# A change to a kernel

A Trainium2 kernel in raw Bass. Each change is traced through the code before it is run; then its result is given, and at the end why.

## The inputs

From the reference program:

~~~python
D_MODEL = 1024
BATCH = 1
SEQ = 512
DEPTH = 2
DEC_BATCH = 8
DEC_SEQ = 1
PAST_LEN = 256
PAGE_SIZE = 128
N_A = DEPTH // 2
N_B = DEPTH - N_A
HEAD_DIM = 64
N_HEADS = D_MODEL // (2 * HEAD_DIM)
QK_DIM = N_HEADS * 2 * HEAD_DIM
V_DIM = N_HEADS * 2 * HEAD_DIM
D_FF = ((8 * D_MODEL // 3 + 255) // 256) * 256
CONV_WIDTH = 31
ROPE_THETA = 10000.0
Q_BLOCK = 128
EPS = 1e-6
LAMBDA_STD = 0.1
kernel_name = "yoco_conformer_diffattn_step"
_drawn_inputs = setup_inputs
def setup_inputs(seed: int = 0) -> dict:
    key = jax.random.key(seed)
    ks = jax.random.split(key, 32)
    n_pages = PAST_LEN // PAGE_SIZE
    n_pool = (DEC_BATCH * n_pages * 5) // 4
    f32 = jnp.float32
    nrm = lambda k, shape, s: jax.random.normal(k, shape, f32) * s
    gain = lambda k, shape: 1.0 + 0.02 * jax.random.normal(k, shape, f32)
    page_table = jax.random.permutation(ks[5], n_pool)[:DEC_BATCH * n_pages]
    page_table = page_table.reshape(DEC_BATCH, n_pages).astype(jnp.int32)
    return {
        "x_prompt": nrm(ks[0], (BATCH, SEQ, D_MODEL), 1.0),
        "x_sample": nrm(ks[1], (DEC_BATCH, DEC_SEQ, D_MODEL), 1.0),
        "state_conv": nrm(ks[2], (N_A, DEC_BATCH, CONV_WIDTH - 1, D_MODEL), 0.5),
        "cache_k": nrm(ks[3], (n_pool, PAGE_SIZE, N_HEADS, 2 * HEAD_DIM), 1.0),
        "cache_v": nrm(ks[4], (n_pool, PAGE_SIZE, N_HEADS, 2 * HEAD_DIM), 1.0),
        "page_table": page_table,
        "norm_ffn": gain(ks[6], (DEPTH, 2, D_MODEL)),
        "ffn_w_in": nrm(ks[7], (DEPTH, 2, D_MODEL, 2 * D_FF), D_MODEL ** -0.5),
        "ffn_w_out": nrm(ks[8], (DEPTH, 2, D_FF, D_MODEL), D_FF ** -0.5),
        "norm_mix": gain(ks[9], (DEPTH, D_MODEL)),
        "conv_w_in": nrm(ks[10], (N_A, D_MODEL, 2 * D_MODEL), D_MODEL ** -0.5),
        "conv_b_in": nrm(ks[11], (N_A, 2 * D_MODEL), 0.02),
        "conv_dw": nrm(ks[12], (N_A, CONV_WIDTH, D_MODEL), CONV_WIDTH ** -0.5),
        "conv_dw_b": nrm(ks[13], (N_A, D_MODEL), 0.02),
        "conv_ln_g": gain(ks[14], (N_A, D_MODEL)),
        "conv_ln_b": nrm(ks[15], (N_A, D_MODEL), 0.02),
        "conv_w_out": nrm(ks[16], (N_A, D_MODEL, D_MODEL), D_MODEL ** -0.5),
        "conv_b_out": nrm(ks[17], (N_A, D_MODEL), 0.02),
        "kv_norm": gain(ks[18], (D_MODEL,)),
        "w_kv": nrm(ks[19], (D_MODEL, QK_DIM + V_DIM), D_MODEL ** -0.5),
        "w_q": nrm(ks[20], (N_B, D_MODEL, QK_DIM), D_MODEL ** -0.5),
        "lambda_q1": nrm(ks[21], (N_B, HEAD_DIM), LAMBDA_STD),
        "lambda_k1": nrm(ks[22], (N_B, HEAD_DIM), LAMBDA_STD),
        "lambda_q2": nrm(ks[23], (N_B, HEAD_DIM), LAMBDA_STD),
        "lambda_k2": nrm(ks[24], (N_B, HEAD_DIM), LAMBDA_STD),
        "subln_g": gain(ks[25], (N_B, 2 * HEAD_DIM)),
        "w_o": nrm(ks[26], (N_B, V_DIM, D_MODEL), V_DIM ** -0.5),
        "norm_final": gain(ks[27], (D_MODEL,)),
    }
def setup_inputs(seed=0):
    import zlib
    import numpy as np
    out = dict(_drawn_inputs(seed))
    spreads = {}
    factors = {'norm_ffn': 3.76,
     'norm_mix': 2.667,
     'conv_b_in': 2.754,
     'conv_ln_g': 3.259,
     'conv_ln_b': 2.867,
     'kv_norm': 2.906,
     'lambda_q1': 4.077,
     'lambda_k1': 6.874,
     'subln_g': 41.346,
     'norm_final': 9.702,
     'conv_b_out': 5.392}
    for name, (base, spread) in spreads.items():
        noise = np.random.default_rng([zlib.crc32(name.encode()), seed]).standard_normal(out[name].shape)
        drawn = base * np.exp(spread * noise) if base else spread * noise
        out[name] = __import__('jax').numpy.asarray(drawn.astype(out[name].dtype))
    for name, factor in factors.items():
        out[name] = (out[name] * factor).astype(out[name].dtype)
    return out
~~~

## The kernel

This version passes the check below. Parts that the changes do not touch are left out, as marked.

~~~python
import math
from contextlib import ExitStack
import numpy as np
import concourse.bass as bass
from concourse import mybir
from concourse.alu_op_type import AluOpType as ALU
F32 = mybir.dt.float32
F32R = mybir.dt.float32r
BF16 = mybir.dt.bfloat16
I32 = mybir.dt.int32
ACT = mybir.ActivationFunctionType
AX = mybir.AxisListType
P = 128
D = 1024
KD = D // P
SEQ = 512
NS = 8
T = SEQ + NS
HALF = T // 2
FF = 2816
KF = FF // P
HEADS = 8
HD = 64
CW = 31
PAST = 256
PAGE = 128
NPG = PAST // PAGE
# ... lines 28 to 33 left out
NEG = -1.0e30
VEC = {}
# ... lines 36 to 41 left out
C_ID, C_ROT, C_MASK, C_PAIR, C_EVEN, C_ODD = 0, P, 2 * P, 3 * P, 3 * P + HD, 3 * P + HD + 1
NCST = C_ODD + 1
# ... lines 44 to 46 left out
    def __init__(self, kind, tiles, chunks, per, weights, j=0):
        self.kind, self.tiles, self.chunks, self.per, self.weights, self.j = kind, tiles, chunks, per, weights, j
# ... lines 49 to 81 left out
def trunk(nc, xT, vec_d, cst_d, rope_d, lam_d, stateT, state, cache_k, cache_v, pages, w_in, w_out, c_in, c_out,
# ... lines 83 to 89 left out
    with ExitStack() as ctx:
        def sb(name, shape, dt=F32):
            return ctx.enter_context(nc.sbuf_tensor(name, shape, dt))
        def sem(name):
            return ctx.enter_context(nc.semaphore(name))
        cursor = [-(-nc.sbuf_base // 32) * 32]
        top = cursor[0]
        def place(name, shape, dt=F32, at=None):
            size = int(np.prod(shape[1:])) * (2 if dt == BF16 else 4)
            if at is None:
                at = cursor[0]
                cursor[0] += -(-size // 32) * 32
            where[name] = (at, at + -(-size // 32) * 32)
            return nc.alloc_sbuf_tensor_at(name, shape, dt, offset=at)
        where = {}
# ... lines 105 to 113 left out
        acc = place("acc", [P, T])
        sq = place("sq", [P, 2, T])
# ... lines 116 to 119 left out
        cst = place("cst", [P, NCST])
# ... lines 121 to 123 left out
        v_s = place("v_s", [P, HEADS, NS])
        neglam = place("neglam", [P, 1])
        pairco = place("pairco", [P, 1])
# ... lines 127 to 133 left out
        mx_s = place("mx_s", [P, 4])
# ... lines 135 to 143 left out
        XG, HH, HL = where["xg_hi"][0], where["h_hi"][0], where["h_lo"][0]
        room = MIX * T * 4
        def over(base, size, items):
            made, at = [], base
            for name, shape in items:
                made.append(place(name, shape, at=at))
                at = where[name][1]
            assert at <= base + size, (items, at - base - size)
            return made
# ... lines 153 to 157 left out
        past, = over(HH + (KF - STATE_TILES) * T * 4, STATE_TILES * T * 4, [("past", [P, KD, CW - 1, NS])])
        weighed, = over(where["sq"][0], 2 * T * 4, [("weighed", [P, CW - 1, NS])])
        k_new, = over(HL, room, [("k_new", [P, KD, T])])
        cs_k, v_tok = over(HH, room, [("cs_k", [P, 2, T]), ("v_tok", [P, KD, SEQ])])
        qT, cs_q, pr = over(HL, room, [("qT", [P, KD, T]), ("cs_q", [P, 2, T]), ("pr", [P, 2, 2, SEQ])])
        kT, at_n, aT, s_dec, p_dec, an_dec = over(HH, room, [
            ("kT", [P, KD, T]), ("at_n", [P, 2, SEQ]), ("aT", [P, 2, SEQ]), ("s_dec", [P, NPG, NS, 2 * HEADS]),
            ("p_dec", [P, PAST + 1]), ("an_dec", [P, NS, HEADS])])
        vT, page = over(XG, 2 * KD * T * 4, [("vT", [P, SEQ // P, D]), ("page", [P, 4, D])])
# ... lines 167 to 177 stand in the diff
        ps_rot = ps_all[:, 6:8, 0:HALF]
        def halves(ap):
            return ap.rearrange("p (a b) -> p a b", a=2)
        raw_full = [sem(f"raw_full{s}") for s in range(4)]
# ... lines 182 to 221 left out
        ln_scaled = sem("ln_scaled")
        ln_done = sem("ln_done")
        dve_self = sem("dve_self")
# ... lines 225 to 232 stand in the diff
        scores_done = sem("scores_done")
        max_done = sem("max_done")
        exp_done = sem("exp_done")
        a_done = sem("a_done")
        aT_done = sem("aT_done")
        aT_copied = sem("aT_copied")
# ... lines 239 to 241 left out
        o_lo_made = sem("o_lo_made")
        kprod_done = sem("kprod_done")
        kred_done = sem("kred_done")
        d_new, d_scores, d_max, d_exp, d_weights = (sem(n) for n in ("d_new", "d_scores", "d_max", "d_exp", "d_weights"))
        d_turned, d_turned_read, d_out, d_squared, d_stat, d_normed = (
            sem(n) for n in ("d_turned", "d_turned_read", "d_out", "d_squared", "d_stat", "d_normed"))
        d_inv, d_spread = sem("d_inv"), sem("d_spread")
        d_cleared, d_av_copied, d_av_turned = sem("d_cleared"), sem("d_av_copied"), sem("d_av_turned")
# ... lines 250 to 259 left out
        def groups(engine, ph, body, first=False, last=False):
# ... lines 261 to 282 left out
        def col(name, i):
            at = VEC[name] + i
            return vec[:, at:at + 1] if isinstance(at, int) else vec[:, bass.ds(at, 1)]
        def at(tensor, m):
# ... lines 287 to 294 left out
        MID_DVE = 10
        EARLY = 5
        Q0 = KIND["q"][0].unit0
# ... lines 298 to 309 stand in the diff
        def _(sp):
            def load_chunk(ph, g, c):
                n = ph.chunk0 + 4 * g + c
                if not (isinstance(n, int) and n < 4):
                    wait_then_address(sp, weights_ready, n - 3)
                dst = raw[:, c, 0:ph.tiles * P].rearrange("p (k c) -> p k c", c=P)
                sp.dma_start(dst, ph.weights(g, c)).then_inc(raw_full[c], 16)
            def page_of(i, cache):
                pg = sp.value_load(pages_s[0:1, i:i + 1], min_val=0, max_val=NPOOL - 1)
                return cache[bass.ds(pg, 1), :, :].rearrange("a t f -> (a t) f")
            def load_page(i):
                if i >= len(K_SLOTS):
                    sp.wait_ge(kprod_done, i - len(K_SLOTS) + 1)
                s = i % len(K_SLOTS)
                sp.dma_start(K_SLOTS[s], page_of(i, cache_k)).then_inc(k_page_full[s], 16)
            def load_q(b):
                if b >= 2:
# ... lines 327 to 338 stand in the diff
            for i in range(len(x_in)):
                k = slice(i * KD // len(x_in), (i + 1) * KD // len(x_in))
                sp.dma_start(x[:, k, :], xT[:, k, :]).then_inc(x_in[i], 16)
            load_chunk(first_chunk, 0, 1)
            sp.dma_start(cst[:, :], cst_d).then_inc(inputs, 16)
            sp.dma_start(lam_row[0:1, :, :], lam_d).then_inc(inputs, 16)
            sp.dma_start(pages_s[0:1, :], pages).then_inc(inputs, 16)
            load_chunk(first_chunk, 0, 2)
            load_chunk(first_chunk, 0, 3)
            sp.dma_start(past[:, :, :, :], stateT).then_inc(in_state, 16)
            for ph in phases:
                if ph.kind == "o":
                    for c in range(4):
                        load_chunk(ph, 0, c)
                    sp.wait_ge(chunk_used, ph.chunk0)
                    sp.wait_ge(rope_done, 2 * KD)
                    for i in range(NS * NPG):
                        load_page(i)
                        if i == 1:
# ... lines 358 to 364 stand in the diff
                elif ph.kind == "conv_in":
                    for g in range(ph.groups):
                        for c in range(4):
                            load_chunk(ph, g, c)
                else:
                    groups(sp, ph, lambda g: [load_chunk(ph, g, c) for c in range(4)
                                              if not (ph is first_chunk and isinstance(g, int))], first=ph is first_chunk)
            sp.wait_ge(kv_out, N_KV_OUT)
            sp.wait_ge(out_done, N_OUT)
        @block.tensor
        def _(pe):
            def chunk(ph, g, c, between=(), tiles=None, halves=(0, 1)):
# ... lines 377 to 379 left out
                slot = c % 2 if ph.per == 1 else c // 2
# ... lines 381 to 384 left out
                for k in tiles or range(ph.tiles):
# ... lines 386 to 398 left out
                    for i, (w, m) in enumerate(((w_hi, hi), (w_hi, lo), (w_lo, hi))):
                        for s in halves:
                            mm = nc.tensor.matmul(unit[slot][:, s, :], w[:, c % 2, k * P:(k + 1) * P],
                                                  m[:, s * HALF:(s + 1) * HALF], start=kk == 0 and i == 0,
                                                  stop=kk == ph.per * ph.tiles - 1 and i == 2)
                if halves[-1] == 1:
                    mm.then_inc(chunk_used, 1)
            def mean(m, src, out):
                for s in range(2):
                    mm = nc.tensor.matmul(out[:, s, :], ones_d[:, :], src[:, s * HALF:(s + 1) * HALF],
                                          start=m == 0, stop=m == KD - 1)
                return mm
            def tap_products(m):
# ... lines 412 to 415 left out
                for i in range(n):
                    if i % PE_TAPS == 0:
                        pe.wait_ge(diag_made, PE_TAPS * m + min(i + PE_TAPS, n))
                    mm = nc.tensor.matmul(ps_all[:, 4 + m % 2, :], diagonal(m, i), glu[:, m % 2, v + i:v + i + SEQ],
                                          start=i == 0, stop=i == n - 1)
                mm.then_inc(pe_tapped, 1)
# ... lines 422 to 424 left out
            def layer_norm(made):
                tap_products(KD - 1)
                for m in range(KD - 3, KD):
                    mm = conv_mean(m)
                mm.then_inc(mean_done, 1)
                pe.wait_ge(rstd_made, made)
                for m in range(KD):
                    pe.wait_ge(squared, 2 * KD + m + 1)
                    mm = mean(m, sq[:, m % 2, :], ps_stat)
                    if m < KD - 1:
                        mm.then_inc(sq_used, 1)
                mm.then_inc(var_done, 1)
            def variance(sums, free):
# ... lines 438 to 442 left out
                for s in range(2):
                    mm = nc.tensor.matmul(ps_stat[:, s, :], ones_d[:, :], acc[:, s * HALF:(s + 1) * HALF], start=True, stop=True)
                mm.then_inc(var_done, 1)
            def turn_v(m):
# ... lines 447 to 451 left out
                for t in range(SEQ // P):
                    mm = nc.tensor.transpose(ps_all[:, 6, t * P:(t + 1) * P], t_gate[:, m % 2, t * P:(t + 1) * P],
                                             cst[:, C_ID:C_ID + P])
                mm.then_inc(v_turned, 1)
            def scores(s):
                h, t = divmod(s, SEQ // P)
                keys = (t + 1) * P
                if s >= 2:
                    pe.wait_ge(exp_done, s - 1)
                for c in range(2):
                    rows = slice(c * HD, (c + 1) * HD)
                    nc.tensor.matmul(ps_all[:, 2 * (s % 2) + c, 0:keys], qT[rows, h, t * P:(t + 1) * P],
                                     kT[rows, h, 0:keys], start=True, stop=False)
                for c in range(2):
                    mm = nc.tensor.matmul(ps_all[:, 2 * (s % 2) + c, keys - P:keys], ident_b[:, :], mask_b[:, :],
                                          start=False, stop=True)
# ... lines 468 to 477 stand in the diff
                h, t = divmod(s, SEQ // P)
                pe.wait_ge(aT_copied, s + 1)
                if s:
                    pe.wait_ge(o_taken, s)
                for k in range(t + 1):
                    mm = nc.tensor.matmul(ps_all[:, 6, t * P:(t + 1) * P], aT[:, s % 2, k * P:(k + 1) * P],
                                          vT[:, k, h * P:(h + 1) * P], start=k == 0, stop=k == t)
                mm.then_inc(o_done, 1)
            def turn_o(h):
                pe.wait_ge(o_normed, h + 1)
                if h:
                    pe.wait_ge(o_lo_made, h)
                for t in range(SEQ // P):
                    mm = nc.tensor.transpose(ps_all[:, 7, t * P:(t + 1) * P], o_raw[h % 2][:, t, :], cst[:, C_ID:C_ID + P])
                mm.then_inc(o_turned, 1)
            def turn_q():
                for h in range(HEADS):
# ... lines 495 to 527 stand in the diff
                turn_q()
                pe.wait_ge(drained, Q0 + KD)
                pe.wait_ge(in_kt, 16)
                pe.wait_ge(mask_made, 2)
# ... lines 532 to 534 left out
                for s in range(STEPS + 4):
                    if s + 2 < STEPS:
                        scores(s + 2)
                    if s < STEPS:
                        turn_a(s)
                    if 1 <= s <= STEPS:
                        if s == 1:
                            pe.wait_ge(in_vt, 16)
# ... lines 543 to 564 stand in the diff
                                 ).then_inc(d_stat, 1)
                o = KIND["o"][0]
                chunk(o, 0, 0, tiles=range(KD // 2), halves=(0,))
                pe.wait_ge(d_inv, 2)
                nc.tensor.matmul(ps_all[:, 4, 0:HD], inv[0:HD, 0:1].broadcast_to([HD, P]), cst[0:HD, C_ID:C_ID + HD],
                                 start=True, stop=True).then_inc(d_spread, 1)
                chunk(o, 0, 0, tiles=range(KD // 2, KD), halves=(0,))
                chunk(o, 0, 1, halves=(0,))
# ... lines 573 to 616 left out
        def _(act):
            def round_hi(ph, g, c):
# ... lines 619 to 623 left out
                nc.scalar.activation(w_hi[:, c % 2, 0:w], raw[:, c, 0:w], ACT.Copy).then_inc(hi_made, 1)
# ... lines 625 to 695 left out
            def conv_in(ph):
# ... lines 697 to 734 left out
                for m in range(KD):
                    act.wait_ge(ln_scaled, m + 1)
                    nc.scalar.activation(t_act[:, m % 2, :], t_gate[:, m % 2, :], ACT.Silu, scale=col("ln_g", m),
                                         bias=col("ln_b", m)).then_inc(ln_done, 1)
                    act.wait_ge(ln_done, m + 1)
                    nc.scalar.activation(h_hi[:, MIX + m, :], t_act[:, m % 2, :], ACT.Copy).then_inc(h_hi_made, 1)
            def swap(r, u):
                act.wait_ge(drained, u + 1)
                for b in range(4):
                    to, of = b * (HD // 2), (b ^ 1) * (HD // 2)
                    act.dma_start(t_out[to:to + HD // 2, r % 2, :], t_gate[of:of + HD // 2, r % 2, :]).then_inc(swapped[r % 2], 16)
# ... lines 746 to 759 left out
            def store_v(m):
                act.wait_ge(v_turned, m + 1)
                nc.scalar.activation(v_tok[:, m, :], ps_all[:, 6, :], ACT.Copy).then_inc(v_copied, 1)
# ... lines 763 to 765 left out
            def v(ph):
# ... lines 767 to 776 left out
                act.dma_start(vs_d, v_s[:, :, :]).then_inc(kv_out, 16)
            def attention():
                def exps(s):
                    keys = (s % 4 + 1) * P
# ... lines 781 to 783 left out
                    for c in range(2):
                        e = nc.scalar.activation(pr[:, s % 2, c, 0:keys], ps_all[:, 2 * (s % 2) + c, 0:keys], ACT.Exp,
                                                 bias=nmx[:, s % 2, c:c + 1],
                                                 accum_out=lsum[:, s // 4 % 2, s % 4, c:c + 1])
                    e.then_inc(exp_done, 1)
                act.wait_ge(q_turned, 1)
                nc.scalar.activation(kprod[0:NS, :].rearrange("p (a c) -> p a c", a=2), ps_all[0:NS, 4:6, :], ACT.Copy
# ... lines 791 to 794 left out
                for s in range(STEPS + 5):
                    if s + 1 < STEPS:
                        exps(s + 1)
# ... lines 798 to 809 stand in the diff
                        o_t = ps_all[:, 6, t * P:(t + 1) * P]
                        nc.scalar.activation(junk[:, :], o_t, ACT.Square, accum_out=ssq[:, h % 2, t:t + 1])
                        nc.scalar.activation(o_raw[h % 2][:, t, :], o_t, ACT.Copy).then_inc(o_taken, 1)
                    h, t = divmod(s - 8, 4)
                    if t == 0 and 0 <= h < HEADS:
# ... lines 815 to 823 stand in the diff
                                     ACT.Copy, scale=sub_g[:, 0:1]).then_inc(o_hi_made, 1)
            for ph in phases:
                if fresh(ph) and ph is not phases[0]:
# ... lines 827 to 844 left out
        def _(dve):
            links = [0]
            def link(instruction):
                links[0] += 1
                instruction.then_inc(dve_self, 1)
                dve.wait_ge(dve_self, links[0])
# ... lines 851 to 857 left out
            def ahead(ph, g, c):
                to = coming(ph, g, c)
# ... lines 860 to 865 left out
            def rms():
                step = 2 * made[0]
# ... lines 868 to 871 left out
                dve.wait_ge(newton, step + 1)
                nc.vector.scalar_tensor_tensor(acc[:, :], acc[:, :], -0.5, rstd[:, :], ALU.mult, ALU.mult).then_inc(newton, 1)
                dve.wait_ge(newton, step + 2)
                nc.vector.scalar_tensor_tensor(rstd[:, :], acc[:, :], 1.5, rstd[:, :], ALU.add, ALU.mult).then_inc(rstd_made, 1)
# ... lines 876 to 883 left out
            for m in range(1, KD):
# ... lines 885 to 887 left out
                nc.vector.tensor_tensor(acc[:, :], acc[:, :], sq[:, m % 2, :], ALU.add).then_inc(summed, 2 if m == 1 else 1)
# ... lines 889 to 982 left out
            def conv_in(ph):
# ... lines 984 to 1022 left out
                for m in range(KD):
                    nc.vector.tensor_tensor(t_gate[:, m % 2, :], conv[:, m, :], rstd[:, :], ALU.mult).then_inc(ln_scaled, 1)
# ... lines 1025 to 1027 left out
            def rotary(ph):
                r0 = 0 if ph.kind == "k" else KD
                cs = cs_k if ph.kind == "k" else cs_q
                def sine(r):
                    dve.wait_ge(swapped[r % 2], 64 * (r // 2 + 1))
                    nc.vector.tensor_tensor(t_out[:, r % 2, :], t_out[:, r % 2, :], cs[:, 1, :], ALU.mult).then_inc(sin_done, 1)
                for g in range(ph.groups):
                    for c in range(4):
# ... lines 1036 to 1039 left out
                        if ph.kind == "q":
                            nc.vector.scalar_tensor_tensor(halves(t_gate[:, r % 2, :]), unit[c % 2], SCALE, halves(rstd[:, :]),
                                                           ALU.mult, ALU.mult).then_inc(drained, 1)
# ... lines 1043 to 1066 left out
            def attention():
                def maxima(s):
                    keys = (s % 4 + 1) * P
                    dve.wait_ge(scores_done, s + 1)
                    nc.vector.tensor_reduce(nmx[:, s % 2, :], ps_all[:, 2 * (s % 2):2 * (s % 2) + 2, 0:keys], AX.X, ALU.max,
                                            negate=True).then_inc(max_done, 1)
                def combine(s):
                    e, keys = s % 2, (s % 4 + 1) * P
                    dve.wait_ge(exp_done, s + 1)
                    both = lsum[:, s // 4 % 2, s % 4, :]
                    link(nc.vector.reciprocal(coef[:, e:e + 1], both[:, 1:2]))
                    link(nc.vector.scalar_tensor_tensor(coef[:, e:e + 1], coef[:, e:e + 1], neglam[:, 0:1], both[:, 0:1], ALU.mult, ALU.mult))
                    if s >= 2:
                        dve.wait_ge(aT_done, s - 1)
# ... lines 1081 to 1109 stand in the diff
                    if s < STEPS:
                        combine(s)
                    if s + 2 < STEPS:
                        maxima(s + 2)
                    h, t = divmod(s - 5, 4)
                    if t == 0 and 0 <= h < HEADS:
                        l0 = lsum[:, h % 2, :, 0]
                        link(nc.vector.scalar_tensor_tensor(var[:, 0:SEQ // P], l0, EPS, l0, ALU.mult, ALU.mult))
                        dve.wait_ge(o_taken, SEQ // P * (h + 1))
                        nc.vector.scalar_tensor_tensor(var[:, 0:SEQ // P], ssq[:, h % 2, :], 1.0 / P, var[:, 0:SEQ // P],
                                                       ALU.mult, ALU.add).then_inc(o_var, 1)
                    h, t = divmod(s - 8, 4)
                    if t == 0 and 0 <= h < HEADS:
# ... lines 1123 to 1136 stand in the diff
                        dve.wait_ge(k_page_full[i % len(K_SLOTS)], 16 * (i // len(K_SLOTS) + 1))
                        if g == 0:
                            dve.wait_ge(qb_full[b % 2], 16 * (b // 2 + 1))
                        nc.vector.tensor_tensor(kprod[:, :], K_SLOTS[i % len(K_SLOTS)], qb[:, b % 2, :], ALU.mult
                                                ).then_inc(kprod_done, 1)
                        dve.wait_ge(kprod_done, i + 1)
# ... lines 1143 to 1151 stand in the diff
                dve.wait_ge(d_spread, 1)
                nc.vector.tensor_tensor(dec_n[:, :], ps_all[:, 4, 0:HD], dec_o[:, :], ALU.mult).then_inc(d_normed, 1)
                dve.wait_ge(o_hi_made, HEADS + 1)
                nc.vector.scalar_tensor_tensor(h_lo[:, MIX:KF, SEQ:T], dec_n[:, :].rearrange("p (h b) -> p h b", h=HEADS),
                                               sub_g[:, 0:1], h_hi[:, MIX:KF, SEQ:T], ALU.mult, ALU.subtract).then_inc(o_lo_made, 1)
# ... lines 1157 to 1178 left out
        def _(pool):
            nc.gpsimd.memset(ones_d[:, :], 1.0 / D).then_inc(const_done, 1)
# ... lines 1181 to 1198 left out
            def up(ph):
                def body(g):
                    for q in range(2):
                        p = ph.pair0 + 2 * g + q
                        pool.wait_ge(act_done, p + 1)
                        nc.gpsimd.tensor_tensor(t_gate[:, q, :], t_act[:, q, :], rstd[:, :], ALU.mult).then_inc(act_scaled, 1)
# ... lines 1205 to 1217 left out
            def rotary(ph):
                r0, u0 = (0, K0) if ph.kind == "k" else (KD, Q0)
                cs, out = (cs_k, k_new) if ph.kind == "k" else (cs_q, qT)
                def both(r):
                    pool.wait_ge(sin_done, r + 1)
                    pool.wait_ge(cos_done, r + 1)
                    nc.gpsimd.tensor_tensor(out[:, r - r0, :], t_act[:, r % 2, :], t_out[:, r % 2, :], ALU.add
                                            ).then_inc(rope_done, 1)
                pool.wait_ge(in_rope[ph.kind == "q"], 16)
                for r in range(r0, r0 + KD):
                    pool.wait_ge(drained, u0 + r - r0 + 1)
                    nc.gpsimd.tensor_tensor(t_act[:, r % 2, :], t_gate[:, r % 2, :], cs[:, 0, :], ALU.mult).then_inc(cos_done, 1)
                    if r > r0:
                        both(r - 1)
# ... lines 1232 to 1237 stand in the diff
                    power(SEQ // P).then_inc(o_inv, 1)
                    pool.wait_ge(o_inv, h + 1)
                    nc.gpsimd.tensor_tensor(o_raw[h % 2], o_raw[h % 2], inv[:, 0:SEQ // P].unsqueeze(2).broadcast_to([P, SEQ // P, P]),
# ... lines 1241 to 1248 stand in the diff
                power(1, HD).then_inc(d_inv, 1)
            def power(n, rows=P):
                return nc.gpsimd.tensor_tensor(inv[0:rows, 0:n], var[0:rows, 0:n], minus_half[0:rows, 0:n], ALU.pow)
            for ph in phases:
# ... lines 1253 to 1261 left out
                elif ph.kind == "v":
                    for m in range(KD):
                        pool.wait_ge(drained, V0 + m + 1)
                        nc.gpsimd.tensor_copy(v_s[:, m, :], t_gate[:, m % 2, SEQ:T]).then_inc(vs_copied, 1)
                else:
                    add_squares()
def kernel(**inputs):
# ... lines 1269 to 1274 left out
    rows = np.concatenate([a[n].reshape(-1, P) for n in (
# ... lines 1276 to 1279 left out
    cst = np.concatenate([np.eye(P, dtype=f32), rot, np.where(i[None, :] > i[:, None], NEG, 0.0).astype(f32),
# ... lines 1281 to 1310 left out
    y, k, v_s, tail = tokens(r["y"]), tokens(r["k_new_out"]), tokens(r["v_new_s"]), tokens(r["conv_tail"])
# ... lines 1312 to 1316 left out
~~~

## The check

Each version is built for the chip and then run in the instruction-level simulator with its race detector on. The run must end, and the outputs must be finite and agree with the reference within bounds. A version can fail by a data race, a semaphore race, a deadlock, NaN or inf, wrong values, a read of memory that it has not written, or a refusal by the build. The simulator fills memory that was never written with NaN and refuses most reads of bytes that still belong to an earlier tile.

## Change 1, to the kernel above

~~~diff
--- before.py
+++ after.py
@@ -167,11 +167,13 @@
         page_4, = over(where["cs_q"][0], 2 * T * 4, [("page_4", [P, D])])
         tg0 = where["t_gate"][0]
         qb, kprod = over(tg0, 6 * T * 4, [("qb", [P, 2, D]), ("kprod", [P, D])])
-        av, = over(XG, SEQ // P * D * 4, [("av", [P, D])])
-        at_dec, own, dec_o, dec_sq, dec_n, fold, z_dec = over(tg0 + D * 4, 2 * D * 4, [("at_dec", [P, NPG, NS, HD + HEADS])] + [
-            (n, [P, HD]) for n in ("own", "dec_o", "dec_sq", "dec_n", "fold")] + [("z_dec", [P, NS, HEADS, 2])])
-        K_SLOTS = [page[:, i, :] for i in range(4)] + [page_4[:, :]]
-        V_SLOTS = K_SLOTS + [qb[:, 0, :]]
+        av, = over(XG, SEQ // P * D * 4, [("av", [P, SEQ])])
+        own, dec_o, dec_sq, dec_n, z_dec = over(where["sq"][0], T * 4, [
+            (n, [P, HD]) for n in ("own", "dec_o", "dec_sq", "dec_n")] + [("z_dec", [P, NS, HEADS, 2])])
+        at_dec = [place("at_dec0", [P, NS * HD], at=where["acc"][0]), place("at_dec1", [P, NS * HD], at=where["sq"][0] + T * 4)]
+        K_SLOTS = [page[:, i, :] for i in range(3)]
+        V_ALL = K_SLOTS + [page[:, 3, :], page_4[:, :]]
+        BATCH = NS // 2
         ps_all = ctx.enter_context(nc.psum_tensor("ps_all", [P, 8, 512], F32))
         unit = [ps_all[:, 2 * s:2 * s + 2, 0:HALF] for s in range(2)]
         ps_stat = ps_all[:, 4:6, 0:HALF]
@@ -225,8 +227,8 @@
         in_kt, in_vt = sem("in_kt"), sem("in_vt")
         vec_in = sem("vec_in")
         x_in = [sem(f"x_in{i}") for i in range(4)]
-        k_page_full = [sem(f"k_page_full{s}") for s in range(5)]
-        v_page_full = [sem(f"v_page_full{s}") for s in range(6)]
+        k_page_full = [sem(f"k_page_full{s}") for s in range(3)]
+        v_page_full = [sem(f"v_page_full{i}") for i in range(NS * NPG)]
         q_turned, q_copied, q_stored = sem("q_turned"), sem("q_copied"), sem("q_stored")
         qb_full = [sem(f"qb_full{s}") for s in range(2)]
         v_page_used = sem("v_page_used")
@@ -298,12 +300,21 @@
         K0 = KIND["k"][0].unit0
         V0 = KIND["v"][0].unit0
         STEPS = HEADS * (SEQ // P)
-        SCORES_AT = NS * NPG + 8
-        TURN_AT = SCORES_AT + 4
+        SCORES_AT = (BATCH * NPG + 4, NS * NPG + 4)
+        TURN_AT = tuple(s + 2 for s in SCORES_AT)
+        V_AT = {17: 0, 19: 1, 21: 2, 23: 3, 25: 4, 27: 5, 29: 6, 31: 7}
         def shares(m):
             return LAST_TAPS if isinstance(m, int) and m == KD - 1 else (DVE_TAPS, PE_TAPS)
         def diagonal(m, i):
             return diag[:, (m + i // PE_TAPS) % 2 if isinstance(m, int) else m, i % PE_TAPS, :]
+        def v_slot(i):
+            n = BATCH * NPG
+            if i < n:
+                return len(K_SLOTS) + i % 2, (i - 2 if i >= 2 else None)
+            j = (i - n) % len(V_ALL)
+            if i - n >= len(V_ALL):
+                return j, i - len(V_ALL)
+            return j, (n - 2 + j - len(K_SLOTS) if j >= len(K_SLOTS) else None)
         def fresh(ph):
             return ph.kind in ("up", "conv_in", "k", "q") and not (ph.kind == "up" and ph.j == 2)
         @block.sync
@@ -327,12 +338,12 @@
                     sp.wait_ge(kprod_done, NPG * (b - 1))
                 sp.dma_start(qb[:, b % 2, :], q_dram[b:b + 1, :].broadcast_to([P, D])).then_inc(qb_full[b % 2], 16)
             def load_v_page(i):
-                if i == 0:
+                slot, before = v_slot(i)
+                if slot < len(K_SLOTS) and before is None:
                     sp.wait_ge(kprod_done, NS * NPG)
-                if i >= len(V_SLOTS):
-                    sp.wait_ge(v_page_used, i - len(V_SLOTS) + 1)
-                s = i % len(V_SLOTS)
-                sp.dma_start(V_SLOTS[s], page_of(i, cache_v)).then_inc(v_page_full[s], 16)
+                if before is not None:
+                    sp.wait_ge(v_page_used, NPG * (before // NPG + 1))
+                sp.dma_start(V_ALL[slot], page_of(i, cache_v)).then_inc(v_page_full[i], 16)
             first_chunk = phases[0]
             sp.dma_start(vec[:, :], vec_d).then_inc(vec_in, 16)
             load_chunk(first_chunk, 0, 0)
@@ -358,7 +369,10 @@
                             sp.wait_ge(q_stored, 16)
                         if i % NPG == 1:
                             load_q(i // NPG)
-                    for i in range(NS * NPG):
+                        if i == 3:
+                            load_v_page(0)
+                            load_v_page(1)
+                    for i in range(2, NS * NPG):
                         load_v_page(i)
                     for c in range(4):
                         load_chunk(ph, 1, c)
@@ -468,10 +482,10 @@
                 mm.then_inc(scores_done, 1)
             def turn_a(s):
                 pe.wait_ge(a_done, s + 1)
-                if s >= 2:
-                    pe.wait_ge(aT_copied, s - 1)
+                if s:
+                    pe.wait_ge(aT_copied, s)
                 for k in range(s % (SEQ // P) + 1):
-                    mm = nc.tensor.transpose(ps_all[:, 4 + s % 2, k * P:(k + 1) * P],
+                    mm = nc.tensor.transpose(ps_all[:, 4, k * P:(k + 1) * P],
                                              at_n[:, s % 2, k * P:(k + 1) * P], cst[:, C_ID:C_ID + P])
                 mm.then_inc(aT_done, 1)
             def values(s):
@@ -495,33 +509,32 @@
                     mm = nc.tensor.transpose(ps_all[0:NS, 4 + h // 4, h % 4 * P:(h % 4 + 1) * P], qT[:, h, SEQ:T],
                                              cst[:, C_ID:C_ID + P])
                 mm.then_inc(q_turned, 1)
-            def sample_scores():
-                pe.wait_ge(o_lo_made, (SCORES_AT - 7) // 4 + 1)
-                pe.wait_ge(kred_done, NS * NPG)
-                pe.wait_ge(d_new, 3)
+            def sample_scores(n):
+                rows, mine = slice(n * HD, (n + 1) * HD), slice(n * BATCH, (n + 1) * BATCH)
+                pe.wait_ge(o_lo_made, (SCORES_AT[n] - 8) // 4 + 1)
+                pe.wait_ge(kred_done, BATCH * NPG * (n + 1))
                 for g in range(NPG):
-                    nc.tensor.transpose(ps_all[:, 7, g * P:(g + 1) * P], s_dec[:, g].rearrange("p b j -> p (b j)"),
-                                        cst[:, C_ID:C_ID + P])
-                nc.tensor.matmul(ps_all[:, 7, PAST:PAST + 1], z_dec[:, :, :, :].rearrange("p b h c -> p (b h c)"),
+                    nc.tensor.matmul(ps_all[rows, 7, g * P:(g + 1) * P], s_dec[:, g, mine].rearrange("p b j -> p (b j)"),
+                                     cst[:, C_ID:C_ID + P], start=True, stop=True)
+                nc.tensor.matmul(ps_all[rows, 7, PAST:PAST + 1], z_dec[:, mine].rearrange("p b h c -> p (b h c)"),
                                  ones_d[:, 0:1], start=True, stop=True).then_inc(d_scores, 1)
-            def turn_samples():
-                pe.wait_ge(o_lo_made, (TURN_AT - 7) // 4 + 1)
-                pe.wait_ge(d_weights, 1)
+            def turn_samples(n):
+                rows, half = slice(n * HD, (n + 1) * HD), HD // 2
+                pe.wait_ge(d_weights, n + 1)
                 for g in range(NPG):
-                    nc.tensor.matmul(ps_all[:, 7, g * HD:(g + 1) * HD], p_dec[:, g * P:(g + 1) * P],
-                                     cst[:, C_PAIR:C_PAIR + HD], start=True, stop=True)
-                nc.tensor.matmul(ps_all[:, 7, 2 * HD:3 * HD], p_dec[:, PAST:PAST + 1].broadcast_to([P, P]),
-                                 cst[:, C_PAIR:C_PAIR + HD], start=True, stop=True).then_inc(d_turned, 1)
+                    nc.tensor.matmul(ps_all[:, 7, g * HD:g * HD + half], p_dec[rows, g * P:(g + 1) * P],
+                                     cst[rows, C_PAIR + n * half:C_PAIR + (n + 1) * half], start=True, stop=True)
+                nc.tensor.matmul(ps_all[:, 7, 2 * HD:2 * HD + half], p_dec[rows, PAST:PAST + 1].broadcast_to([HD, P]),
+                                 cst[rows, C_PAIR + n * half:C_PAIR + (n + 1) * half], start=True, stop=True).then_inc(d_turned, 1)
             def sample_values(b):
+                pe.wait_ge(d_turned_read, b // BATCH + 1)
                 for g in range(NPG):
-                    i = NPG * b + g
-                    pe.wait_ge(v_page_full[i % len(V_SLOTS)], 16 * (i // len(V_SLOTS) + 1))
-                for c in range(2):
-                    for g in range(NPG):
-                        weights = at_dec[:, g].rearrange("p b c -> p (b c)")[:, b * HD:(b + 1) * HD]
-                        mm = nc.tensor.matmul(ps_all[g * HD:(g + 1) * HD, 2 + c, :], weights,
-                                              V_SLOTS[(NPG * b + g) % len(V_SLOTS)][:, c * SEQ:(c + 1) * SEQ],
-                                              start=b == 0, stop=b == NS - 1)
+                    pe.wait_ge(v_page_full[NPG * b + g], 16)
+                for g in range(NPG):
+                    for c in range(2):
+                        mm = nc.tensor.matmul(ps_all[c * HD:(c + 1) * HD, 5, :], at_dec[g][:, b * HD:(b + 1) * HD],
+                                              V_ALL[v_slot(NPG * b + g)[0]][:, c * SEQ:(c + 1) * SEQ],
+                                              start=b == 0 and g == 0, stop=b == NS - 1 and g == NPG - 1)
                 mm.then_inc(v_page_used, NPG)
             def attention():
                 pe.wait_ge(rope_done, 2 * KD)
@@ -543,22 +556,23 @@
                         values(s - 1)
                     h, t = divmod(s - 7, 4)
                     if t == 0 and 0 <= h < HEADS:
-                        if SCORES_AT < s <= SCORES_AT + 4:
-                            pe.wait_ge(d_exp, 1)
-                        if TURN_AT < s <= TURN_AT + 4:
-                            pe.wait_ge(d_turned_read, 1)
+                        for n in range(2):
+                            if TURN_AT[n] < s <= TURN_AT[n] + 4:
+                                pe.wait_ge(d_turned_read, n + 1)
                         turn_o(h)
-                    if s == SCORES_AT:
-                        sample_scores()
-                    if s == TURN_AT:
-                        turn_samples()
-                    if s >= STEPS:
-                        for b in range(*((0, 2), (2, 4), (4, 6), (6, NS))[s - STEPS]):
-                            sample_values(b)
-                pe.wait_ge(d_av_copied, 2)
+                    if s in SCORES_AT:
+                        pe.wait_ge(d_new, 3)
+                        sample_scores(SCORES_AT.index(s))
+                    if s in TURN_AT:
+                        turn_samples(TURN_AT.index(s))
+                    if s in V_AT:
+                        sample_values(V_AT[s])
+                pe.wait_ge(d_av_copied, 1)
                 for h in range(HEADS):
-                    mm = nc.tensor.matmul(ps_all[:, 6, h * NS:(h + 1) * NS], av[:, h * P:(h + 1) * P],
-                                          fold[:, h:HD:HEADS], start=True, stop=True)
+                    at_f, c = h % 4 * P, h // 4
+                    rows = slice(c * HD, (c + 1) * HD)
+                    mm = nc.tensor.matmul(ps_all[:, 6, h * NS:(h + 1) * NS], av[rows, at_f:at_f + P],
+                                          cst[rows, C_ID + c * HD + h:C_ID + (c + 1) * HD:HEADS], start=True, stop=True)
                 mm.then_inc(d_av_turned, 1)
                 pe.wait_ge(d_squared, 1)
                 nc.tensor.matmul(ps_all[0:HD, 4, 0:1], dec_sq[:, :], ones_d[:, 0:1], start=True, stop=True
@@ -798,12 +812,14 @@
                     if s < STEPS:
                         keys = (s % 4 + 1) * P
                         act.wait_ge(aT_done, s + 1)
-                        nc.scalar.activation(aT[:, s % 2, 0:keys], ps_all[:, 4 + s % 2, 0:keys], ACT.Copy
+                        nc.scalar.activation(aT[:, s % 2, 0:keys], ps_all[:, 4, 0:keys], ACT.Copy
                                              ).then_inc(aT_copied, 1)
-                    if s == SCORES_AT + 1:
-                        act.wait_ge(d_max, 1)
-                        nc.scalar.activation(p_dec[:, :], ps_all[:, 7, 0:PAST + 1], ACT.Exp, bias=mx_s[:, 1:2],
-                                             accum_out=mx_s[:, 2:3]).then_inc(d_exp, 1)
+                    if s - 1 in SCORES_AT:
+                        n = SCORES_AT.index(s - 1)
+                        rows = slice(n * HD, (n + 1) * HD)
+                        act.wait_ge(d_max, n + 1)
+                        nc.scalar.activation(p_dec[rows, :], ps_all[rows, 7, 0:PAST + 1], ACT.Exp, bias=mx_s[rows, 1:2],
+                                             accum_out=mx_s[rows, 2:3]).then_inc(d_exp, 1)
                     if 1 <= s <= STEPS:
                         h, t = divmod(s - 1, 4)
                         act.wait_ge(o_done, s)
@@ -815,9 +831,7 @@
                         act.wait_ge(o_turned, h + 1)
                         nc.scalar.activation(h_hi[:, MIX + h, 0:SEQ], ps_all[:, 7, :], ACT.Copy, scale=sub_g[:, 0:1]
                                              ).then_inc(o_hi_made, 1)
-                act.wait_ge(v_page_used, NS * NPG)
-                nc.scalar.activation(av[:, SEQ:D], ps_all[:, 3, :], ACT.Copy).then_inc(d_av_copied, 1)
-                act.wait_ge(d_out, 2)
+                act.wait_ge(d_out, 1)
                 nc.scalar.activation(dec_sq[:, :], dec_o[:, :], ACT.Square).then_inc(d_squared, 1)
                 act.wait_ge(d_normed, 1)
                 nc.scalar.activation(h_hi[:, MIX:KF, SEQ:T], dec_n[:, :].rearrange("p (h b) -> p h b", h=HEADS),
@@ -1081,29 +1095,36 @@
                     nc.vector.scalar_tensor_tensor(at_n[:, e, 0:keys], pr[:, e, 1, 0:keys], coef[:, e:e + 1], pr[:, e, 0, 0:keys],
                                                    ALU.mult, ALU.add).then_inc(a_done, 1)
                 def own_scores():
-                    nc.vector.tensor_tensor(fold[:, :], cst[:, C_ID:C_ID + HD], cst[:, C_ID + HD:C_ID + P], ALU.add)
                     nc.vector.memset(z_dec[:, :, :, :], 0.0).then_inc(d_new, 1)
                     dve.wait_ge(d_new, 1)
                     for c in range(2):
                         rows = slice(c * HD, (c + 1) * HD)
                         nc.vector.scalar_tensor_tensor(z_dec[rows, :, :, c].rearrange("p b h -> p h b"), qT[rows, :, SEQ:T], float(D),
                                                        kT[rows, :, SEQ:T], ALU.mult, ALU.mult).then_inc(d_new, 1)
-                def sample_maxima():
-                    dve.wait_ge(d_scores, 1)
-                    nc.vector.tensor_reduce(mx_s[:, 1:2], ps_all[:, 7, 0:PAST + 1], AX.X, ALU.max, negate=True).then_inc(d_max, 1)
-                def sample_weights():
-                    dve.wait_ge(d_exp, 1)
-                    link(nc.vector.reciprocal(mx_s[:, 3:4], mx_s[:, 2:3]))
-                    link(nc.vector.tensor_tensor(mx_s[:, 0:1], mx_s[:, 3:4], pairco[:, :], ALU.mult))
-                    nc.vector.tensor_scalar(p_dec[:, :], p_dec[:, :], mx_s[:, 0:1], None, ALU.mult).then_inc(d_weights, 1)
-                def take_weights():
-                    dve.wait_ge(d_turned, 1)
-                    dve.wait_ge(d_cleared, 1)
-                    link(nc.vector.tensor_copy(an_dec[:, :, :], ps_all[:, 7, 2 * HD:3 * HD].rearrange("p (b h) -> p b h", b=NS)))
-                    nc.vector.tensor_copy(at_dec[:, :, :, 0:HEADS], ps_all[:, 7, 0:2 * HD].rearrange("p (g b h) -> p g b h", g=NPG, b=NS)
-                                          ).then_inc(d_turned_read, 1)
-                    nc.vector.tensor_tensor(own[:, :].rearrange("p (h b) -> p h b", h=HEADS), an_dec[:, :, :].rearrange("p b h -> p h b"),
-                                            v_s[:, :, :], ALU.mult).then_inc(d_out, 1)
+                def sample_maxima(n):
+                    rows = slice(n * HD, (n + 1) * HD)
+                    dve.wait_ge(d_scores, n + 1)
+                    nc.vector.tensor_reduce(mx_s[rows, 1:2], ps_all[rows, 7, 0:PAST + 1], AX.X, ALU.max, negate=True).then_inc(d_max, 1)
+                def sample_weights(n):
+                    rows = slice(n * HD, (n + 1) * HD)
+                    dve.wait_ge(d_exp, n + 1)
+                    link(nc.vector.reciprocal(mx_s[rows, 3:4], mx_s[rows, 2:3]))
+                    link(nc.vector.tensor_tensor(mx_s[rows, 0:1], mx_s[rows, 3:4], pairco[rows, :], ALU.mult))
+                    nc.vector.tensor_scalar(p_dec[rows, :], p_dec[rows, :], mx_s[rows, 0:1], None, ALU.mult).then_inc(d_weights, 1)
+                def take_weights(n):
+                    mine = slice(n * BATCH, (n + 1) * BATCH)
+                    dve.wait_ge(d_turned, n + 1)
+                    dve.wait_ge(d_cleared, 2)
+                    half, step = HD // 2, HD + HEADS
+                    for g in range(NPG):
+                        first = (n * BATCH * step - n * HD, n * HD)
+                        to = at_dec[g][:, first[0]:first[0] + BATCH * step].rearrange("p (b c) -> p b c", c=step)
+                        nc.vector.tensor_copy(to[:, :, first[1]:first[1] + HEADS],
+                                              ps_all[:, 7, g * HD:g * HD + half].rearrange("p (b h) -> p b h", b=BATCH))
+                    link(nc.vector.tensor_copy(an_dec[:, mine, :], ps_all[:, 7, 2 * HD:2 * HD + half].rearrange("p (b h) -> p b h", b=BATCH)))
+                    nc.vector.tensor_tensor(own[:, :].rearrange("p (h b) -> p h b", h=HEADS)[:, :, mine],
+                                            an_dec[:, mine, :].rearrange("p b h -> p h b"), v_s[:, :, mine], ALU.mult
+                                            ).then_inc(d_turned_read, 1)
                 maxima(0)
                 maxima(1)
                 for s in range(STEPS + 6):
@@ -1123,14 +1144,14 @@
                         dve.wait_ge(o_hi_made, h + 1)
                         nc.vector.scalar_tensor_tensor(h_lo[:, MIX + h, 0:SEQ], ps_all[:, 7, :], sub_g[:, 0:1], h_hi[:, MIX + h, 0:SEQ],
                                                        ALU.mult, ALU.subtract).then_inc(o_lo_made, 1)
-                    if s == 4 + NS * NPG:
+                    if s == 3:
                         own_scores()
-                    if s == SCORES_AT + 1:
-                        sample_maxima()
-                    if s == SCORES_AT + 2:
-                        sample_weights()
-                    if s == TURN_AT + 1:
-                        take_weights()
+                    if s - 1 in SCORES_AT:
+                        sample_maxima(SCORES_AT.index(s - 1))
+                    if s - 2 in SCORES_AT:
+                        sample_weights(SCORES_AT.index(s - 2))
+                    if s - 2 in TURN_AT:
+                        take_weights(TURN_AT.index(s - 2))
                     if 4 <= s < 4 + NS * NPG:
                         i = s - 4
                         b, g = divmod(i, NPG)
@@ -1143,9 +1164,9 @@
                         nc.vector.tensor_reduce(s_dec[:, g, b, :], kprod[:, :].rearrange("p (j d) -> p j d", d=HD), AX.X,
                                                 ALU.add).then_inc(kred_done, 1)
                 dve.wait_ge(v_page_used, NS * NPG)
-                nc.vector.tensor_copy(av[:, 0:SEQ], ps_all[:, 2, :]).then_inc(d_av_copied, 1)
+                nc.vector.tensor_copy(av[:, :], ps_all[:, 5, :]).then_inc(d_av_copied, 1)
                 dve.wait_ge(d_av_turned, 1)
-                dve.wait_ge(d_out, 1)
+                dve.wait_ge(d_turned_read, 2)
                 nc.vector.tensor_tensor(dec_o[:, :], ps_all[:, 6, 0:HD], own[:, :], ALU.add).then_inc(d_out, 1)
                 dve.wait_ge(d_stat, 1)
                 nc.vector.tensor_scalar(var[0:HD, 0:1], ps_all[0:HD, 4, 0:1], D / P, EPS, ALU.mult, ALU.add).then_inc(d_inv, 1)
@@ -1232,6 +1253,8 @@
                 both(r0 + KD - 1)
             def attention():
                 pool.wait_ge(chunk_used, KIND["o"][0].chunk0)
+                for g in range(NPG):
+                    nc.gpsimd.memset(at_dec[g][:, :], 0.0).then_inc(d_cleared, 1)
                 pool.dma_start(vT[:, :, :], v_d.rearrange("(t p) f -> p t f", p=P)).then_inc(in_vt, 16)
                 def head_power(h):
                     pool.wait_ge(o_var, h + 1)
@@ -1241,8 +1264,6 @@
                                             ALU.mult).then_inc(o_normed, 1)
                 for h in range(NS * NPG // 4):
                     head_power(h)
-                pool.wait_ge(kred_done, NS * NPG)
-                nc.gpsimd.memset(at_dec[:, :, :, :], 0.0).then_inc(d_cleared, 1)
                 for h in range(NS * NPG // 4, HEADS):
                     head_power(h)
                 pool.wait_ge(d_inv, 1)
~~~

### Trace

1. The hunks, in order.
- Placement: `av` shrinks to [P, 512]; `own`, `dec_o`, `dec_sq`, `dec_n`, `z_dec` move to the first half of `sq`; `at_dec` becomes two [P, 512] buffers on `acc` and the second half of `sq`; K slots fall to 3; `V_ALL` has 5.
- Semaphores: `k_page_full` has 3, `v_page_full` has 16.
- Constants: `SCORES_AT`, `TURN_AT`, `V_AT`, `v_slot`.
- Sync queue: `load_v_page` takes slots from `v_slot`; V pages 0 and 1 go out inside the K loop.
- PE: `turn_a` uses bank 4 only; `sample_scores(n)` and `turn_samples(n)` use bank 7; `sample_values` uses bank 5; the loop schedule and the final selection into bank 6 change.
- ACT: copies of `aT`, the sample exp per half, no second `av` copy.
- DVE: `own_scores`, `sample_maxima`, `sample_weights`, `take_weights` by halves at new steps; one `av` copy.
- Pool: the clear of `at_dec` moves to the start of attention.

2. Sizes. T = 520, so T*4 = 2080 bytes. The four [P, 64] tensors take 1024 bytes and `z_dec` 512, 1536 in all. `at_dec1` starts at 2080 in `sq` and takes 2048, ending at 4128 of 4160. `at_dec0` takes 2048 of the 2080 in `acc`. Nothing overlaps.

3. Does the early Pool memset overtake the q phase's use of `acc` or `sq`? Pool first waits `chunk_used` up to the o phase. The q drain shown reads `rstd`, and its last units reuse banks drained after `rstd` was made. PE's bank-reuse waits are in lines left out, so this rests on them, with no visible fault.

4. V slots, with n = 8. Pages 0 to 7 alternate over slots 3 and 4, page i replacing i-2. Pages 8, 9, 10 take slots 0, 1, 2 after `kprod_done` 16. Page 11 takes slot 3 and waits for `v_page_used` 2*(6//2+1) = 8; page 12 takes slot 4 and also waits 8; page 13 replaces 8 and waits 10; page 15 replaces 10 and waits 12. Each value is reached by the batch that read the old page: b=3 brings 8, b=4 brings 10, b=5 brings 12. Every page has its own semaphore, waited at 16, so no foreign increment meets a wait.

5. K slots. Page i >= 3 waits `kprod_done` i-2, the product of page i-3, and DVE waits 16*(i//3+1). Page 15 needs `kprod_done` 13, made at DVE s=16. V page 2 comes after it on the sync queue and is wanted by PE at s=19. That order is satisfiable on its own.

6. Weight layout. For n=0 the view starts at 0 with step 72 and writes columns 72b+h. For n=1 it starts at 4*72-64 = 224, covers 288 columns to 512, and writes at 64 within each group, giving 288+72b'+h. `sample_values(b)` reads columns 64b to 64b+63, where the weights sit at 8b+h. The final selection takes rows c*64+8b+h. The values come out right.

7. The single bank 4 in `turn_a`. `turn_a(s)` waits `aT_copied` s, raised by ACT's iteration s-1. `values(s-1)` already demanded that count in the same iteration, so the wait closes.

8. Step numbers: BATCH = 4, NPG = 2, so `SCORES_AT` = (12, 20) and `TURN_AT` = (14, 22). At PE s=12, `sample_scores(0)` waits `o_lo_made` (12-8)//4+1 = 2, `kred_done` 8 and `d_new` 3. DVE makes `o_lo_made` 2 in s=12, from h=1; it needs `scores_done` 15 for `maxima(14)`, and PE issued `scores(14)` at the top of s=12. `kred_done` 8 comes in DVE s=11, and `own_scores` ran in s=3. All are met.

9. DVE s=13 takes the maximum, ACT s=13 the exp, DVE s=14 the weights. PE s=14 waits `d_weights` 1. DVE s=14 must first pass `maxima(16)`, wanting `scores_done` 17, and PE issued `scores(16)` at the top of s=14. `turn_samples(0)` then runs and raises `d_turned` to 1.

10. Who reads bank 7 before the next `turn_o`, and when? PE s=15: `divmod(8, 4)` gives h=2, t=0, so `turn_o` is due. The test `if TURN_AT[n] < s <= TURN_AT[n] + 4` is 14 < 15 <= 18 for n=0, so PE executes `pe.wait_ge(d_turned_read, 1)`. Only `take_weights` raises that semaphore, called under `if s - 2 in TURN_AT`, so at DVE s=16.

11. What must DVE do in s=16 before that call? The loop body opens with `combine(16)`, then `if s + 2 < STEPS: maxima(s + 2)`. `combine(16)` wants `exp_done` 17 and `aT_done` 15. ACT's `exps(16)` runs in its s=15, its maximum came in DVE s=14, and `turn_a(14)` is done, so it passes. `maxima(18)` then does `dve.wait_ge(scores_done, 19)`.

12. Can `scores_done` be 19? PE issues `scores(s + 2)` at the top of iteration s. With scores 0 and 1 ahead of the loop, the top of s=15 issued `scores(17)`, the eighteenth increment. The nineteenth is `scores(18)`, at the top of PE s=16, behind the blocked wait of s=15. The loop is closed: PE waits for `d_turned_read`, DVE waits for `scores_done` 19. No other engine increments either one. PE's sequence has no path around the wait, since it is a sequencer wait in program order.

13. Does the removed version's shape explain a misreading here? Its `TURN_AT` was 28, the read came at DVE s=29, and the next `turn_o` was at s=31. The new `turn_o` stands one step after the turn and one step before the DVE read, so the count in step 12 holds. The second half repeats it: PE s=23 wants DVE s=24, whose `maxima(26)` wants PE s=24.

14. A remaining place. The last selection multiplies rows 0-63 for h=0..3 and rows 64-127 for h=4..7, all into bank 6 with no wait between h=3 and h=4. The PSUM page of the Trainium skill says different row tiles writing one bank at the same time collide. This is a possible bank conflict, but it lies after the attention loop and is never reached.

15. Forecast: the circular wait between PE s=15 and DVE s=16 occurs on every schedule and comes before the possible conflict in bank 6. Nothing printed before it shows a race or an illegal operand. The run should stop in a deadlock.

Verdict before the run: it deadlocks (chance of passing: 4 in 100).

### Result

The version deadlocked.

~~~text
DeadlockException: Deadlock detected!
simulate(): machine quiescent with 24 timeline(s) still parked — deadlock:
  core 0 I-10406: parked on SemWait { wait: SyncWait { sync_type: semaphore, id: 185, ant_name: Some("aT_done"), wait_mode: sem_ge_imm, wait_value: Some(17), wait_reg: None }, receive_overhead_ns: 8 }
  core 0 I-12841: parked on SemWait { wait: SyncWait { sync_type: semaphore, id: 181, ant_name: Some("scores_done"), wait_mode: sem_ge_imm, wait_value: Some(19), wait_reg: None }, receive_overhead_ns: 7 }
  core 0 I-13585: parked on SemWait { wait: SyncWait { sync_type: semaphore, id: 189, ant_name: Some("o_var"), wait_mode: sem_ge_imm, wait_value: Some(4), wait_reg: None }, receive_overhead_ns: 35 }
[cut]
~~~

## Trying a fix

Steps 10 to 12 found it: `scores_done` 19 is DVE's `maxima(18)`; ACT's `aT_done` 17 and Pool's `o_var` 4 only follow; PE's entry is cut. `take_weights` must run one step earlier, both halves. Separately, step 14's row tiles in bank 6 need one full-height tile.

~~~diff
--- before.py
+++ after.py
@@ -571,7 +571,6 @@
                 for h in range(HEADS):
                     at_f, c = h % 4 * P, h // 4
-                    rows = slice(c * HD, (c + 1) * HD)
-                    mm = nc.tensor.matmul(ps_all[:, 6, h * NS:(h + 1) * NS], av[rows, at_f:at_f + P],
-                                          cst[rows, C_ID + c * HD + h:C_ID + (c + 1) * HD:HEADS], start=True, stop=True)
+                    mm = nc.tensor.matmul(ps_all[:, 6, h * NS:(h + 1) * NS], av[:, at_f:at_f + P],
+                                          cst[:, C_ID + c * HD + h:C_ID + (c + 1) * HD:HEADS], start=True, stop=True)
                 mm.then_inc(d_av_turned, 1)
                 pe.wait_ge(d_squared, 1)
@@ -1151,6 +1150,6 @@
                     if s - 2 in SCORES_AT:
                         sample_weights(SCORES_AT.index(s - 2))
-                    if s - 2 in TURN_AT:
-                        take_weights(TURN_AT.index(s - 2))
+                    if s - 1 in TURN_AT:
+                        take_weights(TURN_AT.index(s - 1))
                     if 4 <= s < 4 + NS * NPG:
                         i = s - 4
~~~

At DVE s=15 and s=23 only `maxima(17)` and `maxima(25)` precede `take_weights`; PE issues those scores before its wait, and `d_turned` was raised one step earlier. The full-height selection adds only products with identity zeros, and every row of `av` is written. The V slots and K slots count out to the end. The main risk is a race the deadlock hid, in `acc` or `sq`, whose other uses are partly left out. Chance of passing: 80 in 100.

The patched version passed the check.

The pass confirms that the attention loop now ends in the simulator; a chip run was not made. The patch cures the fault and keeps both halves of the change; what it gives up is one step between turn and read. "only `maxima(17)` and `maxima(25)` precede" is wrong: `combine(15)` and `combine(23)` do too, but their waits need nothing that PE issues after its own wait. The bank 6 hunk was not run alone, so it is not proven.

## Why change 1 failed

The deciding rule comes from the code: each engine meets its waits in program order, so a wait may not stand in front of work that its own signal depends on. In the earlier kernel the read stood at DVE s=29 and the next `turn_o` at PE s=31, which kept the two apart. By the printed waits a chip would hang too (not run).

The trace in hindsight. The forecast was right, and by the real cause. Steps 10 to 12 decided it and hold.

Step 7 is false in "`values(s-1)` already demanded that count in the same iteration": in iteration s, `turn_a(s)` is issued before `values(s-1)`, and the earlier `values(s-2)` demanded only s-1. The new wait is still satisfiable, as ACT iteration s-1 raises `aT_copied` to s.

Step 3 rested on left-out lines; the patched version keeps that clear and passes, so in the simulator it is sound. The bank 6 doubt of step 14 was not reached in this run. The patched version does not have it, as its selection uses all 128 rows in every matmul.

To carry over. When a hand-over between two engines is moved to other steps of software-pipelined loops, write down for the step of each new wait what the producer must pass first, and check that whatever of it depends on the waiting engine, directly or through a third engine, is issued there before its own wait.
